# A change to a kernel

A Trainium2 kernel in Tile. Each change is traced through the code before it is run; then its result is given, and at the end why.

## The reference

~~~python
import numpy as np
def setup_inputs():
    batch, n_heads, seq_len, head_dim = 4, 8, 1024, 64
    return {
        "q": np.random.randn(batch, n_heads, seq_len, head_dim).astype(np.float32) * 0.1,
        "k": np.random.randn(batch, n_heads, seq_len, head_dim).astype(np.float32) * 0.1,
        "v": np.random.randn(batch, n_heads, seq_len, head_dim).astype(np.float32) * 0.1,
        "bias": np.random.randn(1, 1, seq_len, seq_len).astype(np.float32) * 0.1,
    }
def reference(q: np.ndarray, k: np.ndarray, v: np.ndarray, bias: np.ndarray) -> np.ndarray:
    head_dim = q.shape[-1]
    scale = 1.0 / np.sqrt(head_dim)
    scores = scale * np.matmul(q, k.transpose(0, 1, 3, 2))
    scores = scores + bias
    scores_max = np.max(scores, axis=-1, keepdims=True)
    attn = np.exp(scores - scores_max) / (np.sum(np.exp(scores - scores_max), axis=-1, keepdims=True) + 1e-8)
    return np.matmul(attn, v).astype(np.float32)
import numpy as _np_drawn
_drawn = setup_inputs
def setup_inputs():
    _np_drawn.random.seed(101306910)
    return _drawn()
~~~

## The kernel

This version passes the check below.

~~~python
from contextlib import ExitStack
import concourse.bass as bass
import concourse.tile as tile
from concourse import mybir
from concourse.masks import make_identity
from concourse._compat import with_exitstack
F32 = mybir.dt.float32
BF = mybir.dt.bfloat16
ACTF = mybir.ActivationFunctionType
ALU = mybir.AluOpType
I32, U16 = mybir.dt.int32, mybir.dt.uint16
@with_exitstack
def kernel_body(
    ctx: ExitStack,
    tc: tile.TileContext,
    q: bass.AP,
    k: bass.AP,
    v: bass.AP,
    bias: bass.AP,
    out: bass.AP,
):
    nc = tc.nc
    B, H, S, D = q.shape
    P = 128
    NCH = S // P
    D1 = D + 1
    NP = B * H // 2
    scale = 1.0 / (D ** 0.5)
    qf = q.rearrange("b (g t) (p c) d -> (b g) p t (c d)", t=2, p=P)
    kf = k.rearrange("b (g t) (p c) d -> (b g) p t (c d)", t=2, p=P)
    vf = v.rearrange("b (g t) (p c) d -> (b g) p t c d", t=2, p=P)
    of = out.rearrange("b h (p c) d -> p (b h) c d", p=P)
    bf_ = bias.rearrange("a b (p c) k -> p (a b c) k", p=P)
    GROUPS = (4, 6, 6)
    RING = 9
    NE = 9
    C0 = 3
    consts = ctx.enter_context(tc.tile_pool(name="consts", bufs=1))
    land = ctx.enter_context(tc.tile_pool(name="land", bufs=3))
    vland = ctx.enter_context(tc.tile_pool(name="vland", bufs=2))
    raw = ctx.enter_context(tc.tile_pool(name="raw", bufs=2))
    kq = ctx.enter_context(tc.tile_pool(name="kq", bufs=RING))
    ep = ctx.enter_context(tc.tile_pool(name="ep", bufs=NE))
    op = ctx.enter_context(tc.tile_pool(name="op", bufs=2))
    dp = ctx.enter_context(tc.tile_pool(name="dp", bufs=2))
    dy = ctx.enter_context(tc.tile_pool(name="dy", bufs=3))
    de = ctx.enter_context(tc.tile_pool(name="de", bufs=2))
    small = ctx.enter_context(tc.tile_pool(name="small", bufs=4))
    ps_s = ctx.enter_context(tc.tile_pool(name="ps_s", bufs=1, space=bass.MemoryType.PSUM))
    ps_x = ctx.enter_context(tc.tile_pool(name="ps_x", bufs=1, space=bass.MemoryType.PSUM))
    ident = consts.tile([P, P], BF)
    ident8 = consts.tile([P, P], BF)
    warm = consts.tile([P, 1], F32)
    sgn = consts.tile([P, 1], F32)
    qs = consts.tile([P, NCH, P], BF)
    qz = [consts.tile([P, NCH, P], BF, name=f"qz{x}") for x in range(2)]
    zeros = consts.tile([P, 512], BF)
    braw = consts.tile([P, NCH, S], BF)
    vall = consts.tile([P, 2 * NP, NCH, D1], BF)
    b0f = dp.tile([P, S], F32, name="df")
    q0f = dy.tile([P, S], I32, name="dy").bitcast(F32)[:, :2 * C0 * D].rearrange("p (t c d) -> p t c d", t=2, d=D)
    q0r = consts.tile([P, 2, NCH - C0, D], BF)
    k0f = dp.tile([P, S], F32, name="dt").rearrange("p (t c d) -> p t c d", t=2, d=D)
    places = [ps_s.tile([P, 2, 512], F32, name=f"pl{x}") for x in range(3)]
    slots = []
    batches = []
    first_pair, split_pair, group_of = set(), set(), {}
    pr0 = 0
    for g, n in enumerate(GROUPS):
        heads = list(range(2 * pr0, 2 * (pr0 + n)))
        rounds = []
        a = (len(heads) * 2 // 3 + 1) // 2 * 2
        tail = [(2, c, h, h == heads[a]) for c in (3, 4) for h in heads[a:]]
        assert len(tail) <= a
        middle = [[(0, 3, h, h == heads[0]), (1, 4, h, h == heads[0])] + tail[i:i + 1] for i, h in enumerate(heads[:a])]
        ends = [[[(x, c + x, h, h == heads[0] and (go or g == 0)) for x in range(3)] for h in heads]
                for go, c in enumerate((5, 0) if g % 2 else (0, 5))]
        rounds = ends[0] + middle + ends[1]
        first_pair.add(pr0)
        group_of[pr0] = g
        split_pair.add(heads[a] // 2)
        for i in range(0, len(rounds), 2):
            b = []
            for r in rounds[i:i + 2]:
                b += range(len(slots), len(slots) + len(r))
                slots += r
            batches.append(b)
        pr0 += n
    last = [s for s in batches[-1] if s >= len(slots) - len(rounds[-1])]
    batches[-1] = batches[-1][:-len(last)]
    batches.append(last)
    NS, NB = len(slots), len(batches)
    batch_of = {s: b for b, ss in enumerate(batches) for s in ss}
    assert sorted(x[1:3] for x in slots) == sorted((c, h) for c in range(NCH) for h in range(2 * NP))
    first_slot = {}
    last_slot = {}
    for s, x in enumerate(slots):
        first_slot.setdefault(x[2] // 2, s)
        last_slot[x[2] // 2] = s
    before = {}
    at_place = {}
    for s, x in enumerate(slots):
        before[s] = at_place.get(x[0])
        at_place[x[0]] = s
    dslots = set()
    may_d = [x[0] == 2 and 24 < s < NS - 18 and not any(y[3] for y in slots[s:s + 4]) for s, x in enumerate(slots)]
    raws, lands, arrs = {}, {}, {}
    def load_k(pr):
        lands[pr, 1] = t = land.tile([P, 2, NCH, D], BF, name="k16")
        nc.gpsimd.dma_start(out=t.rearrange("p t c d -> p t (c d)"), in_=kf[pr])
    def load_q(pr, cs):
        if pr == 0:
            lands[0, 0] = q0r
        elif (pr, 0) not in lands:
            lands[pr, 0] = land.tile([P, 2, NCH, D], BF, name="q16")
        to = lands[pr, 0] if pr == 0 else lands[pr, 0][:, :, cs, :]
        nc.gpsimd.dma_start(out=to.rearrange("p t c d -> p t (c d)"),
                            in_=qf[pr][:, :, cs.start * D:cs.stop * D])
    def side_by_side(pr, x, cs):
        n = cs.stop - cs.start
        raws[pr, x, cs.start] = t = raw.tile([P, NCH, 2, D], BF, name="qk"[x] + "r")
        nc.vector.tensor_copy(t[:, :n].rearrange("p c t d -> p t c d"), lands[pr, x][:] if pr == 0 else lands[pr, x][:, :, cs, :])
    def load_v(pr):
        if pr < GROUPS[0]:
            lands[pr, "v"] = vland.tile([P, 2, NCH, D], BF, name="v16")
            nc.gpsimd.dma_start(out=lands[pr, "v"].rearrange("p t c d -> p t (c d)"),
                                in_=vf[pr].rearrange("p t c d -> p t (c d)"))
            return
        for t in range(2):
            nc.gpsimd.dma_start(out=vall[:, 2 * pr + t, :, :D], in_=vf[pr, :, t])
    def arrays(pr):
        if pr not in arrs:
            t = {x: kq.tile([P, NCH, P], BF, name=x) for x in (("ko", "ke", "qo", "qe") if pr else ("ko", "qo"))}
            if pr in split_pair:
                t["qs"] = qs
            if pr in first_pair:
                t["qz"] = qz[group_of[pr] % 2]
            arrs[pr] = t
        return arrs[pr]
    def linked(pr):
        return pr + 1 < NP
    def transposes(pr, which, c0, n, tag, px=None, at=0, to=None):
        if px is None:
            px = ps_x.tile([P, n, P], BF, tag=tag, name="px")
        for c in range(at, to or n):
            nc.tensor.transpose(px[:, c, :], raws[pr, which, c0][:, c].rearrange("p t d -> p (t d)"), ident[:])
        return px
    def copy_out(pr, which, c0, n, px):
        t = arrays(pr)
        cs = slice(c0, c0 + n)
        if which:
            nc.vector.tensor_copy(t["ko"][:, cs, :], px[:])
        else:
            nc.vector.tensor_scalar(t["qo"][:, cs, :], px[:], sgn[:], None, op0=ALU.mult)
    def double(pr, which, c0, n, part, w):
        t = arrays(pr)
        cs = slice(c0, c0 + n)
        rows = slice(D, P) if part == 1 else slice(0, D)
        to = arrays(pr + 1) if part == 1 else t
        if which:
            w.tensor_copy(to["ke"][rows, cs, :], t["ko"][rows, cs, :])
        else:
            w.tensor_scalar(to[("qe", "qe", "qs", "qz")[part]][rows, cs, :], t["qo"][rows, cs, :], -1.0, 1.0,
                            op0=ALU.mult, op1=ALU.mult)
    def parts(pr, which):
        return ([0] if pr else []) + ([1] if linked(pr) else []) + (
            [] if which else [2] * (pr in split_pair) + [3] * (pr in first_pair))
    def operands(s):
        x, c, h, start = slots[s]
        pr = h // 2
        t = arrs[pr]
        if start:
            return t["ko"], t["qz"] if pr in first_pair else t["qs"]
        return (t["ko"], t["qo"]) if h % 2 else (t["ke"], t["qe"])
    def fill_half(s, b, what):
        x, c, h, start = slots[s]
        kk, qq = operands(s)
        for i in range(4):
            kc = 4 * b + i
            to = places[x][:, b, i * P:(i + 1) * P]
            if what == "b":
                nc.tensor.matmul(to, braw[:, c, :].rearrange("p (kp kc) -> p kc kp", kc=NCH)[:, kc, :], ident8[:],
                                 start=i == 0, stop=False, skip_group_check=True)
            else:
                nc.tensor.matmul(to, kk[:, kc, :], qq[:, c, :], start=False, stop=True, skip_group_check=True)
    def fill(s):
        for what in "bs" if slots[s][3] else "s":
            for b in range(2):
                fill_half(s, b, what)
    etile = {}
    def exp(s):
        etile[s] = ep.tile([P, NCH, P], BF, name="E")
        e = etile[s].rearrange("p (b c) q -> p b (c q)", b=2)
        n = 1 if s == 0 else 2
        for i in range(0, 2, n):
            nc.scalar.activation(e[:, i:i + n].rearrange("p b x -> p (b x)"),
                                 places[slots[s][0]][:, i:i + n].rearrange("p b x -> p (b x)"), ACTF.Exp, scale=scale)
    G, Q, V = 2.1636577, 0.079166021, 8.3923227
    LOG2E = 1.4426950408889634
    N = NCH * P
    def d_steps(s):
        t = {}
        w = nc.vector
        def fixed():
            t["y"] = dy.tile([P, N], I32, name="dy")
            t["lo"] = t["y"].bitcast(U16).rearrange("p (q w) -> p q w", w=2)[:, :, 0]
            w.tensor_scalar(t["y"][:], places[slots[s][0]].rearrange("p b x -> p (b x)"), scale * LOG2E * 65536.0,
                            127.0 * 65536.0, op0=ALU.mult, op1=ALU.add)
        def frac():
            t["f"] = dp.tile([P, N], F32, name="df")
            w.tensor_scalar(t["f"][:], t["lo"], G / 65536.0, None, op0=ALU.mult)
        def roots():
            t["t"] = dp.tile([P, N], F32, name="dt")
            w.scalar_tensor_tensor(t["t"][:], t["f"][:], -G, t["f"][:], op0=ALU.add, op1=ALU.mult)
        def rest():
            w.scalar_tensor_tensor(t["f"][:], t["t"][:], Q, t["f"][:], op0=ALU.mult, op1=ALU.add)
        def curve():
            w.scalar_tensor_tensor(t["t"][:], t["f"][:], V, t["t"][:], op0=ALU.add, op1=ALU.mult)
        def last():
            etile[s] = de.tile([P, NCH, P], BF, name="de")
            w.scalar_tensor_tensor(etile[s].bitcast(U16).rearrange("p c q -> p (c q)"), t["y"][:], 1.0 / 512.0, t["t"][:],
                                   op0=ALU.mult, op1=ALU.add)
        return [(1140, fixed), (605, frac), (1135, roots), (1135, rest), (1135, curve), (1135, last)]
    bank = {}
    def av(s, b, tag):
        if b not in bank:
            bank[b] = [ps_x.tile([P, 7, D1], F32, tag=tag, name="po"), []]
        po, units = bank[b]
        j = len(units)
        units.append(s)
        h = slots[s][2]
        for kc in range(NCH):
            nc.tensor.matmul(po[:, j, :], etile[s][:, kc, :], vall[:, h, kc, :], start=j == 0 and kc == 0,
                             stop=kc == NCH - 1, skip_group_check=True)
    def evac(b):
        po, units = bank[b]
        n = len(units)
        rs = small.tile([P, 7, 1], F32, name="rs")
        nc.vector.reciprocal(rs[:, :n, :], po[:, :n, D:D1])
        ob = op.tile([P, 7, D], F32, name="ob")
        nc.vector.tensor_tensor(ob[:, :n, :], po[:, :n, :D], rs[:, :n, :].to_broadcast([P, n, D]), op=ALU.mult)
        stores = []
        j = 0
        while j < n:
            x, c, h, start = slots[units[j]]
            i = j + 1
            while i < n and slots[units[i]][1:3] == (c + i - j, h):
                i += 1
            stores.append((of[:, h, c:c + i - j, :], ob[:, j:i, :]))
            j = i
        return stores
    with tc.manual_schedule():
        half = NCH // 2
        nc.sync.dma_start(out=q0f[:], in_=qf[0][:, :, :C0 * D].rearrange("p t (c d) -> p t c d", d=D))
        nc.scalar.dma_start(out=b0f[:], in_=bf_[:, 0, :])
        for i in range(2):
            nc.sync.dma_start(out=k0f[:, :, i * half:(i + 1) * half].rearrange("p t c d -> p t (c d)"),
                              in_=kf[0][:, :, i * half * D:(i + 1) * half * D])
        nc.vector.memset(zeros[:], 0.0)
        nc.vector.memset(warm[:], 0.0)
        nc.vector.memset(sgn[:D, :], -1.0)
        nc.vector.memset(sgn[D:, :], 1.0)
        nc.scalar.activation(warm[:], warm[:], ACTF.Exp)
        make_identity(nc, ident[:])
        nc.gpsimd.memset(qz[0][D:, :, :], 0.0)
        nc.gpsimd.memset(qs[D:, :, :], 0.0)
        first, rest = slice(0, C0), slice(C0, NCH)
        for c in (1, 2):
            nc.gpsimd.dma_start(out=braw[:, c, :], in_=bf_[:, c, :])
        load_k(1)
        load_q(1, first)
        load_v(0)
        load_k(2)
        load_q(2, first)
        load_v(1)
        load_k(3)
        load_q(3, first)
        nc.gpsimd.dma_start(out=braw[:, 3, :], in_=bf_[:, 3, :])
        for i in range(10):
            nc.tensor.matmul(places[2][:, 0, :], zeros[:, :P], zeros[:], start=True, stop=True)
        qr0 = raws[0, 0, 0] = consts.tile([P, C0, 2, D], BF, name="qr0")
        kr0 = [raw.tile([P, NCH, 2, D], BF, name="kr") for i in range(2)]
        raws[0, 1, 0], raws[0, 1, half] = kr0
        t0 = arrays(0)
        nc.vector.memset(vall[:, :, :, D:D1], 1.0)
        nc.vector.memset(qz[1][D:, :, :], 0.0)
        nc.vector.tensor_scalar(ident8[:], ident[:], 1.0 / scale, None, op0=ALU.mult)
        nc.vector.tensor_copy(qr0.rearrange("p c t d -> p t c d"), q0f[:])
        nc.vector.tensor_copy(kr0[0][:, :half].rearrange("p c t d -> p t c d"), k0f[:, :, :half])
        nc.scalar.copy(braw[:, 0, :], b0f[:])
        nc.scalar.copy(kr0[1][:, :half].rearrange("p c t d -> p t c d"), k0f[:, :, half:])
        pq = transposes(0, 0, 0, C0, "xa")
        pk = transposes(0, 1, 0, half, "xb")
        nc.vector.tensor_scalar(t0["qz"][:D, :C0, :], pq[:D], 1.0, None, op0=ALU.mult)
        copy_out(0, 1, 0, half, pk)
        copy_out(0, 0, 0, C0, pq)
        for i in range(2):
            fill_half(0, i, "b")
        fill_half(0, 0, "s")
        copy_out(0, 1, half, half, transposes(0, 1, half, half, "xb"))
        fill_half(0, 1, "s")
        double(0, 1, 0, NCH, 1, nc.vector)
        double(0, 0, 0, C0, 1, nc.vector)
        load_q(0, rest)
        load_v(2)
        load_q(3, rest)
        nc.gpsimd.dma_start(out=braw[:, 4, :], in_=bf_[:, 4, :])
        load_q(1, rest)
        load_q(2, rest)
        load_v(3)
        for c in range(5, NCH):
            nc.gpsimd.dma_start(out=braw[:, c, :], in_=bf_[:, c, :])
        FILL, AV = 450, 265
        L_PE, L_ACT, L_DVE = 205, 210, 140
        EXP = 906
        ISSUE, COPY = 70, 4000
        T0 = 7400.0
        bias_at = {0: T0, 1: 8300, 2: 9700, 3: 20800, 4: 25600, 5: 30500, 6: 32000, 7: 33500}
        land_at = {(1, 1, 0): 11300, (1, 0, 0): 12100, (2, 1, 0): 15200, (2, 0, 0): 15800, (3, 1, 0): 18700,
                   (3, 0, 0): 19300, (0, 0, C0): 21700, (3, 0, C0): 24200, (1, 0, C0): 26600, (2, 0, C0): 27600}
        v_at, vland_at = {}, {0: 13600, 1: 17200, 2: 23200, 3: 29200}
        t_dma = 33500
        t_pe, t_act, t_dve, t_pool = T0, T0, T0, T0 + 20000
        filled, used = {0: T0 + L_PE}, {}
        av_done = {}
        e_at = {}
        x_free = {"xa": T0, "xb": T0}
        ready = {("ko", 0): T0, ("qo", 0, 0): T0, ("qz", 0, 0): T0, ("qe1", 1, 0): T0 + 800, ("ke1", 1): T0 + 800}
        raw_at = {}
        q_items = [(p, 0, 0, C0) for p in range(1, GROUPS[0])] + [(p, 0, C0, NCH - C0) for p in (0, 3, 1, 2)]
        q_items += [(p, 0, 0, NCH) for p in range(GROUPS[0], NP)]
        k_items = [(p, 1, 0, NCH) for p in range(1, NP)]
        n1 = GROUPS[0] - 1
        pieces = [y for x in zip(k_items[:n1], q_items[:n1]) for y in x] + q_items[n1:n1 + GROUPS[0]]
        pieces += [y for x in zip(k_items[n1:], q_items[n1 + GROUPS[0]:]) for y in x]
        need_at = {}
        for p, which, c0, n in pieces:
            need_at[p, which, c0] = min(s for s, x in enumerate(slots) if x[2] // 2 == p and (c0 == 0 or x[1] >= c0))
        queue = {x: [s for s, y in enumerate(slots) if y[0] == x] for x in range(3)}
        queue[0].pop(0)
        next_fill, next_act = 1, 0
        avq = list(range(NS))
        acts = [0]
        dav = []
        dve_q = []
        b_tag = {}
        half_done = []
        waiting, free_lands, loads = [], set(), list(range(GROUPS[0], NP))
        sp_q, t_sp = [], T0
        AHEAD = 60
        DEP = 115
        ROOM = 5000
        MARGIN = 250
        WINDOW = 4
        def part(pr, c):
            return C0 if pr < GROUPS[0] and c >= C0 else 0
        def keys(s):
            x, c, h, start = slots[s]
            pr = h // 2
            if start:
                return [("ko", pr), ("qz" if pr in first_pair else "qs", pr, part(pr, c))]
            if h % 2:
                return [("ko", pr), ("qo", pr, part(pr, c))]
            return [("ke", pr), ("ke1", pr), ("qe", pr, part(pr, c)), ("qe1", pr, part(pr - 1, c))]
        def arrange(pr, which, c0, n):
            if (pr, which, c0) not in land_at:
                waiting.append((pr, which, c0, n))
                return
            urgent = need_at[pr, which, c0] - next_fill < 12
            cost = 90 + 40 * n
            def run(t2):
                side_by_side(pr, which, slice(c0, c0 + n))
                raw_at[pr, which, c0] = t2 + cost + L_DVE
                if which == 0 and c0 + n == NCH:
                    free_lands.add(pr)
                    while loads and loads[0] - 3 in free_lands:
                        load(loads.pop(0), t2)
            dve_q.append((land_at[pr, which, c0], 0 if urgent else 2, cost, run))
        def load(pr, t):
            load_k(pr)
            load_q(pr, slice(0, NCH))
            land_at[pr, 1, 0] = dma(pool(t, 750), 1800)
            land_at[pr, 0, 0] = dma(pool(t, 750), 1800)
            for p in [pr - 1] * (pr > GROUPS[0]) + [pr] * (pr + 1 == NP):
                load_v(p)
                v_at[p] = dma(pool(0, 1900), 4800)
            for x in [x for x in waiting if x[0] == pr]:
                waiting.remove(x)
                arrange(*x)
        def move_v(pr):
            def run(t2):
                nc.vector.tensor_copy(vall[:, 2 * pr:2 * pr + 2, :, :D], lands[pr, "v"][:])
                v_at[pr] = t2 + 340 + L_DVE
            dve_q.append((vland_at[pr], 0.3, 340, run))
        def dma(at, cost):
            nonlocal t_dma
            t_dma = max(t_dma, at) + cost
            return t_dma + 2500
        def doubles(pr, which, c0, n, t2, urgent):
            for x in parts(pr, which):
                key = (("ke", "ke1")[x], pr + (x == 1)) if which else (("qe", "qe1", "qs", "qz")[x], pr + (x == 1), c0)
                if which and pr >= GROUPS[0]:
                    sp_q.append((t2 + L_DVE, lambda t3, x=x, key=key: copy_k(pr, x, key, t3)))
                elif which or urgent:
                    cost = 90 + 38 * n
                    def run(t3, x=x, key=key, cost=cost):
                        double(pr, which, c0, n, x, nc.vector)
                        ready[key] = t3 + cost + L_DVE
                    dve_q.append((t2, 0.2 if urgent else 2, cost, run))
                else:
                    double(pr, which, c0, n, x, nc.gpsimd)
                    pool(t2)
                    ready[key] = pool(0, 125 * n + 100) + 300
        def copy_k(pr, x, key, t):
            rows = slice(D, P) if x else slice(0, D)
            nc.sync.dma_start(out=arrays(pr + x)["ke"][rows], in_=arrs[pr]["ko"][rows])
            ready[key] = t + COPY
        def get(key):
            return ready.get(key)
        def act_free(s=None):
            t = t_act
            for j in range(next_act, len(acts)):
                t = max(t, filled[acts[j]]) + EXP
                if acts[j] == s:
                    break
            return t
        def fill_ready(s):
            p = before[s]
            t = 0.0
            if p is not None:
                if p in used:
                    t = used[p]
                elif p in filled and p not in dslots:
                    t = act_free(p) + L_ACT
                else:
                    return None
            for key in keys(s):
                if get(key) is None:
                    return None
                t = max(t, get(key))
            if slots[s][3]:
                if slots[s][1] not in bias_at:
                    return None
                t = max(t, bias_at[slots[s][1]])
            return t
        def pe_cands():
            out = []
            for x in range(3):
                if not queue[x] or queue[x][0] > next_fill + WINDOW:
                    continue
                s = queue[x][0]
                r = fill_ready(s)
                if r is not None and (before[s] is None or before[s] in used):
                    cost = FILL * (2 if slots[s][3] else 1)
                    def do(t, s=s, x=x, cost=cost):
                        nonlocal next_fill
                        fill(s)
                        filled[s] = t + cost + L_PE
                        queue[x].pop(0)
                        next_fill = min([y[0] for y in queue.values() if y], default=NS)
                        if may_d[s] and backlog(t) < ROOM:
                            dslots.add(s)
                            avq.remove(s)
                            start_d(s)
                        else:
                            acts.append(s)
                    out.append((max(t_pe, r), cost, do, 0, s))
            if avq:
                s = avq[0]
                b = batch_of[s]
                if s in e_at and slots[s][2] // 2 in v_at:
                    r = max(e_at[s], v_at[slots[s][2] // 2])
                    tag = b_tag.get(b)
                    if tag is None:
                        f, tag = min((x_free[y], y) for y in x_free)
                        r = max(r, f)
                    if r < 1e11:
                        def do(t, s=s, b=b, tag=tag):
                            b_tag[b] = tag
                            x_free[tag] = 1e12
                            av(s, b, tag)
                            avq.pop(0)
                            av_done[s] = t + AV
                            rest = [y for y in avq if batch_of[y] == b]
                            if not rest:
                                while dav and dav[0][0] <= t + AV + 300 and len(bank[b][1]) < 7:
                                    y = dav.pop(0)[1]
                                    av(y, b, tag)
                                    t += AV
                                close(b, tag, t + AV + L_PE)
                        out.append((max(t_pe, r), AV, do, 1, 0))
            elif dav:
                r, s = dav[0]
                f, tag = min((x_free[y], y) for y in x_free)
                r = max(r, f)
                if r < 1e11:
                    def do(t, s=s, tag=tag):
                        dav.pop(0)
                        x_free[tag] = 1e12
                        av(s, NB + s, tag)
                        close(NB + s, tag, t + AV + L_PE)
                    out.append((max(t_pe, r), AV, do, 1, 0))
            if pieces:
                pr, which, c0, n = pieces[0]
                need = need_at[pr, which, c0]
                ring = pr + 1 - RING
                lag = len([s for s in avq[:NE] if s in e_at])
                if ((pr, which, c0) in raw_at and next_fill >= need - AHEAD and (ring < 0 or last_slot[ring] < next_fill)
                        and (lag < 6 or need - next_fill < 8 or half_done)):
                    f, tag = half_done[0] if half_done else min((x_free[y], y) for y in x_free)
                    r = max(f, raw_at[pr, which, c0])
                    to = n if half_done else (n + 1) // 2
                    cost = (n // 2 if half_done else to) * 56
                    urgent = need - next_fill < 12
                    if r < 1e11:
                        def begin(t, pr=pr, which=which, c0=c0, n=n, tag=tag, to=to):
                            px = transposes(pr, which, c0, n, tag, to=to)
                            x_free[tag] = 1e12
                            half_done[:] = [(t, tag), px, to]
                        def end(t, pr=pr, which=which, c0=c0, n=n, tag=tag, cost=cost):
                            pieces.pop(0)
                            px = transposes(pr, which, c0, n, tag, px=half_done[1], at=half_done[2])
                            half_done.clear()
                            items = k_items if which else q_items
                            i = items.index((pr, which, c0, n)) + 2
                            if i < len(items):
                                arrange(*items[i])
                            def run(t2):
                                copy_out(pr, which, c0, n, px)
                                done = t2 + 60 * n + 150
                                x_free[tag] = done + L_DVE
                                if which:
                                    ready["ko", pr] = done + L_DVE
                                else:
                                    ready["qo", pr, c0] = done + L_DVE
                                doubles(pr, which, c0, n, done, urgent)
                            dve_q.append((t + cost + L_PE, 0 if urgent else 2, 60 * n + 150, run))
                        out.append((max(t_pe, r), cost, end if half_done else begin, 2 if next_fill < need - 9 else 0.5, 0))
            return out
        def pool(at, cost=0):
            nonlocal t_pool
            t_pool = max(t_pool, at) + cost
            return t_pool
        def close(b, tag, t):
            units = bank[b][1]
            cost = 230 + 120 + 67 * len(units)
            def run(t2):
                for to, of_ in evac(b):
                    sp_q.append((t2 + cost + L_DVE, lambda t3, to=to, of_=of_: nc.sync.dma_start(out=to, in_=of_)))
                x_free[tag] = t2 + cost + L_DVE
            dve_q.append((t, 1, cost, run))
        chains, d_wait = [], []
        def backlog(t):
            x = max(0, t_dve - t) + sum(y[2] for y in dve_q if y[0] < t + 3000 and y[1] < 3)
            return x + sum(sum(y[0] for y in c) for c in chains) / 2 + sum(sum(y[0] for y in c[1:]) for r, s, c in d_wait) / 2
        def start_d(s):
            steps = d_steps(s)
            def first(t):
                steps[0][1]()
                used[s] = t + steps[0][0] + L_DVE
                d_wait.append((t + steps[0][0] + DEP, s, steps))
                next_chain(t)
            dve_q.append((filled[s], 0.5, steps[0][0], first))
        def next_chain(t):
            if d_wait and len(chains) < 2:
                r, s, steps = d_wait.pop(0)
                chains.append(steps[1:])
                step(s, chains[-1], max(r, t))
        def step(s, left, t):
            cost = left[0][0]
            def run(t2):
                left.pop(0)[1]()
                if left:
                    step(s, left, t2 + cost + DEP)
                    return
                dav.append((t2 + cost + L_DVE, s))
                chains[:] = [x for x in chains if x is not left]
                next_chain(t2 + cost)
            dve_q.append((t, 3, cost, run))
        def pe_pick():
            c = pe_cands()
            if not c:
                return None
            fills = [x for x in c if x[3] == 0]
            others = [x for x in c if x[3] != 0]
            now = [x for x in fills if x[0] <= t_pe]
            if now:
                return min(now, key=lambda x: x[4])
            limit = 1e12
            r = [y for y in (fill_ready(z[0]) for z in queue.values() if z and z[0] <= next_fill + WINDOW) if y is not None]
            if r:
                limit = max(min(r), act_free() - FILL - L_PE - MARGIN)
            ok = [x for x in others if x[0] + x[1] <= limit]
            return min(ok + fills, key=lambda x: (x[0], x[3])) if ok + fills else None
        def dve_pick():
            if not dve_q:
                return None
            best = min(dve_q, key=lambda x: (max(x[0], t_dve), x[1]))
            start = max(best[0], t_dve)
            if best[1] >= 3:
                soon = [x for x in dve_q if x[1] < 3 and x[0] < start + 350]
                if soon:
                    best = min(soon, key=lambda x: (x[0], x[1]))
            return best
        for pr in range(GROUPS[0]):
            move_v(pr)
        for x in k_items[:2] + q_items[:2]:
            arrange(*x)
        while next_fill < NS or next_act < len(acts) or avq or dav or dve_q or sp_q:
            c = []
            if next_act < len(acts):
                s = acts[next_act]
                if next_act < NE or acts[next_act - NE] in av_done:
                    r = max(t_act, filled[s], av_done[acts[next_act - NE]] if next_act >= NE else 0)
                    c.append((r, 0))
            d = dve_pick()
            if d:
                c.append((max(t_dve, d[0]), 1))
            p = pe_pick()
            if p:
                c.append((p[0], 2))
            if sp_q:
                o = min(sp_q, key=lambda x: x[0])
                c.append((max(t_sp, o[0]), 3))
            if not c:
                p = min(pe_cands(), key=lambda x: x[0])
                c.append((p[0], 2))
            t, who = min(c)
            if who == 0:
                s = acts[next_act]
                exp(s)
                t_act = t + EXP
                next_act += 1
                used[s] = e_at[s] = t_act + L_ACT
            elif who == 1:
                dve_q.remove(d)
                t_dve = t + d[2]
                d[3](t)
            elif who == 3:
                sp_q.remove(o)
                t_sp = t + ISSUE
                o[1](t)
            else:
                t_pe = t + p[1]
                p[2](t)
_INS = ['q', 'k', 'v', 'bias']
_OUTS = [((4, 8, 1024, 64), 'float32')]
def kernel(**inputs):
    import numpy as _np
    import concourse.bacc as _bacc
    import concourse.tile as _tile
    from concourse import mybir as _mybir
    from concourse.bass_utils import run_bass_kernel_spmd as _run
    nc = _bacc.Bacc("TRN2", target_bir_lowering=False, num_devices=1)
    arrays, args = {}, []
    for name in _INS:
        a = _np.ascontiguousarray(inputs[name])
        if a.dtype.kind in "iu":
            a = a.astype(_np.int64)
        arrays[f"in_{name}_dram"] = a
        args.append(nc.dram_tensor(f"in_{name}_dram", a.shape, _mybir.dt.from_np(a.dtype), kind="ExternalInput").ap())
    for i, (shape, dtype) in enumerate(_OUTS):
        dt = _mybir.dt.from_np(_np.dtype(dtype))
        args.append(nc.dram_tensor(f"out_{i}_dram", shape, dt, kind="ExternalOutput").ap())
    with _tile.TileContext(nc) as tc:
        kernel_body(tc, *args)
    r = _run(nc, [arrays], core_ids=[0])
    got = tuple(r.results[0][f"out_{i}_dram"] for i in range(len(_OUTS)))
    return got[0]
~~~

## The check

Each version is built for the chip and then run in the instruction-level simulator with its race detector on. The run must end, and the outputs must be finite and agree with the reference within bounds. A version can fail by a data race, a semaphore race, a deadlock, NaN or inf, wrong values, a read of memory that it has not written, or a refusal by the build. The simulator fills memory that was never written with NaN and refuses most reads of bytes that still belong to an earlier tile. Tile gives a tile its slot at its first write; tiles of one tag take their slots in the order in which the code first writes them, while other ready work may be reordered; a deadlock over slots is found when the kernel is built. The race detector takes semaphore waits and drains, with what follows from them, as order. Queue order serves between TensorE's matmuls and transposes, except in the row-tile case below; on another engine it does not order a compute instruction's write after an earlier compute instruction's read, whatever the distance. It also counts as data races, when nothing orders them, two engines on one PSUM bank and 32-partition quadrant, reads included; two matmuls from different row tiles of one tiling mode into one bank and quadrant; and two Pool instructions in which different Q7 cores both read or both write the same 16 partitions, the cores being counted from each operand's start partition. A wait on an engine's compute instruction covers its earlier compute instructions. Most reads of SBUF or PSUM bytes last written under another tensor's name are refused, padding included.

## Change 1, to the kernel above

~~~diff
--- before.py
+++ after.py
@@ -188,13 +188,12 @@
             for b in range(2):
                 fill_half(s, b, what)
     etile = {}
-    def exp(s):
-        etile[s] = ep.tile([P, NCH, P], BF, name="E")
+    def exp(s, i=0, n=2):
+        if i == 0:
+            etile[s] = ep.tile([P, NCH, P], BF, name="E")
         e = etile[s].rearrange("p (b c) q -> p b (c q)", b=2)
-        n = 1 if s == 0 else 2
-        for i in range(0, 2, n):
-            nc.scalar.activation(e[:, i:i + n].rearrange("p b x -> p (b x)"),
-                                 places[slots[s][0]][:, i:i + n].rearrange("p b x -> p (b x)"), ACTF.Exp, scale=scale)
+        nc.scalar.activation(e[:, i:i + n].rearrange("p b x -> p (b x)"),
+                             places[slots[s][0]][:, i:i + n].rearrange("p b x -> p (b x)"), ACTF.Exp, scale=scale)
     G, Q, V = 2.1636577, 0.079166021, 8.3923227
     LOG2E = 1.4426950408889634
     N = NCH * P
@@ -291,14 +290,18 @@
         nc.scalar.copy(kr0[1][:, :half].rearrange("p c t d -> p t c d"), k0f[:, :, half:])
         pq = transposes(0, 0, 0, C0, "xa")
         pk = transposes(0, 1, 0, half, "xb")
+        pk2 = places[2].bitcast(BF)[:, 1, :half * P].rearrange("p (c x) -> p c x", x=P)
         nc.vector.tensor_scalar(t0["qz"][:D, :C0, :], pq[:D], 1.0, None, op0=ALU.mult)
         copy_out(0, 1, 0, half, pk)
-        copy_out(0, 0, 0, C0, pq)
         for i in range(2):
             fill_half(0, i, "b")
+        transposes(0, 1, half, half, None, px=pk2)
+        copy_out(0, 1, half, half, pk2)
+        copy_out(0, 0, 0, C0, pq)
         fill_half(0, 0, "s")
-        copy_out(0, 1, half, half, transposes(0, 1, half, half, "xb"))
+        exp(0, 0, 1)
         fill_half(0, 1, "s")
+        exp(0, 1, 1)
         double(0, 1, 0, NCH, 1, nc.vector)
         double(0, 0, 0, C0, 1, nc.vector)
         load_q(0, rest)
@@ -310,20 +313,20 @@
         load_v(3)
         for c in range(5, NCH):
             nc.gpsimd.dma_start(out=braw[:, c, :], in_=bf_[:, c, :])
-        FILL, AV = 450, 265
+        FILL, BIAS, AV = 452, 500, 274
         L_PE, L_ACT, L_DVE = 205, 210, 140
         EXP = 906
         ISSUE, COPY = 70, 4000
-        T0 = 7400.0
-        bias_at = {0: T0, 1: 8300, 2: 9700, 3: 20800, 4: 25600, 5: 30500, 6: 32000, 7: 33500}
-        land_at = {(1, 1, 0): 11300, (1, 0, 0): 12100, (2, 1, 0): 15200, (2, 0, 0): 15800, (3, 1, 0): 18700,
-                   (3, 0, 0): 19300, (0, 0, C0): 21700, (3, 0, C0): 24200, (1, 0, C0): 26600, (2, 0, C0): 27600}
-        v_at, vland_at = {}, {0: 13600, 1: 17200, 2: 23200, 3: 29200}
-        t_dma = 33500
-        t_pe, t_act, t_dve, t_pool = T0, T0, T0, T0 + 20000
-        filled, used = {0: T0 + L_PE}, {}
+        T0 = 8600.0
+        bias_at = {0: T0, 1: max(T0, 8100), 2: 9300, 3: 19400, 4: 24000, 5: 28700, 6: 30300, 7: 31900}
+        land_at = {(1, 1, 0): 10500, (1, 0, 0): 11100, (2, 1, 0): 13700, (2, 0, 0): 14300, (3, 1, 0): 17700,
+                   (3, 0, 0): 18000, (0, 0, C0): 20200, (3, 0, C0): 22300, (1, 0, C0): 24800, (2, 0, C0): 25600}
+        v_at, vland_at = {}, {0: 12500, 1: 15600, 2: 21400, 3: 27400}
+        t_dma = 31900
+        t_pe, t_act, t_dve, t_pool = T0, 9300.0, 9400.0, 27400
+        filled, used = {0: T0}, {0: 9300 + L_ACT}
         av_done = {}
-        e_at = {}
+        e_at = {0: used[0]}
         x_free = {"xa": T0, "xb": T0}
         ready = {("ko", 0): T0, ("qo", 0, 0): T0, ("qz", 0, 0): T0, ("qe1", 1, 0): T0 + 800, ("ke1", 1): T0 + 800}
         raw_at = {}
@@ -338,7 +341,7 @@
             need_at[p, which, c0] = min(s for s, x in enumerate(slots) if x[2] // 2 == p and (c0 == 0 or x[1] >= c0))
         queue = {x: [s for s, y in enumerate(slots) if y[0] == x] for x in range(3)}
         queue[0].pop(0)
-        next_fill, next_act = 1, 0
+        next_fill, next_act = 1, 1
         avq = list(range(NS))
         acts = [0]
         dav = []
@@ -379,11 +382,11 @@
         def load(pr, t):
             load_k(pr)
             load_q(pr, slice(0, NCH))
-            land_at[pr, 1, 0] = dma(pool(t, 750), 1800)
-            land_at[pr, 0, 0] = dma(pool(t, 750), 1800)
+            land_at[pr, 1, 0] = dma(pool(t, 750), 1400)
+            land_at[pr, 0, 0] = dma(pool(t, 750), 1400)
             for p in [pr - 1] * (pr > GROUPS[0]) + [pr] * (pr + 1 == NP):
                 load_v(p)
-                v_at[p] = dma(pool(0, 1900), 4800)
+                v_at[p] = dma(pool(0, 1900), 2400)
             for x in [x for x in waiting if x[0] == pr]:
                 waiting.remove(x)
                 arrange(*x)
@@ -394,19 +397,19 @@
             dve_q.append((vland_at[pr], 0.3, 340, run))
         def dma(at, cost):
             nonlocal t_dma
-            t_dma = max(t_dma, at) + cost
-            return t_dma + 2500
+            t_dma = max(t_dma + cost, at + 4700)
+            return t_dma + 200
         def doubles(pr, which, c0, n, t2, urgent):
             for x in parts(pr, which):
                 key = (("ke", "ke1")[x], pr + (x == 1)) if which else (("qe", "qe1", "qs", "qz")[x], pr + (x == 1), c0)
                 if which and pr >= GROUPS[0]:
                     sp_q.append((t2 + L_DVE, lambda t3, x=x, key=key: copy_k(pr, x, key, t3)))
                 elif which or urgent:
-                    cost = 90 + 38 * n
+                    cost = 130 + 38 * n
                     def run(t3, x=x, key=key, cost=cost):
                         double(pr, which, c0, n, x, nc.vector)
                         ready[key] = t3 + cost + L_DVE
-                    dve_q.append((t2, 0.2 if urgent else 2, cost, run))
+                    dve_q.append((t2, (0.2, 0.4, 0.4, 0.2)[x] if urgent else 2, cost, run))
                 else:
                     double(pr, which, c0, n, x, nc.gpsimd)
                     pool(t2)
@@ -451,14 +454,14 @@
                 s = queue[x][0]
                 r = fill_ready(s)
                 if r is not None and (before[s] is None or before[s] in used):
-                    cost = FILL * (2 if slots[s][3] else 1)
+                    cost = FILL + BIAS * bool(slots[s][3])
                     def do(t, s=s, x=x, cost=cost):
                         nonlocal next_fill
                         fill(s)
                         filled[s] = t + cost + L_PE
                         queue[x].pop(0)
                         next_fill = min([y[0] for y in queue.values() if y], default=NS)
-                        if may_d[s] and backlog(t) < ROOM:
+                        if may_d[s] and backlog(t) < ROOM and len(open_d) < 3:
                             dslots.add(s)
                             avq.remove(s)
                             start_d(s)
@@ -506,7 +509,7 @@
                 ring = pr + 1 - RING
                 lag = len([s for s in avq[:NE] if s in e_at])
                 if ((pr, which, c0) in raw_at and next_fill >= need - AHEAD and (ring < 0 or last_slot[ring] < next_fill)
-                        and (lag < 6 or need - next_fill < 8 or half_done)):
+                        and (lag < 4 or need - next_fill < 8 or half_done)):
                     f, tag = half_done[0] if half_done else min((x_free[y], y) for y in x_free)
                     r = max(f, raw_at[pr, which, c0])
                     to = n if half_done else (n + 1) // 2
@@ -527,14 +530,14 @@
                                 arrange(*items[i])
                             def run(t2):
                                 copy_out(pr, which, c0, n, px)
-                                done = t2 + 60 * n + 150
+                                done = t2 + 60 * n + (140 if which else 300)
                                 x_free[tag] = done + L_DVE
                                 if which:
                                     ready["ko", pr] = done + L_DVE
                                 else:
                                     ready["qo", pr, c0] = done + L_DVE
                                 doubles(pr, which, c0, n, done, urgent)
-                            dve_q.append((t + cost + L_PE, 0 if urgent else 2, 60 * n + 150, run))
+                            dve_q.append((t + cost + L_PE, 0 if urgent else 2, 60 * n + (140 if which else 300), run))
                         out.append((max(t_pe, r), cost, end if half_done else begin, 2 if next_fill < need - 9 else 0.5, 0))
             return out
         def pool(at, cost=0):
@@ -549,12 +552,13 @@
                     sp_q.append((t2 + cost + L_DVE, lambda t3, to=to, of_=of_: nc.sync.dma_start(out=to, in_=of_)))
                 x_free[tag] = t2 + cost + L_DVE
             dve_q.append((t, 1, cost, run))
-        chains, d_wait = [], []
+        chains, d_wait, open_d = [], [], set()
         def backlog(t):
             x = max(0, t_dve - t) + sum(y[2] for y in dve_q if y[0] < t + 3000 and y[1] < 3)
             return x + sum(sum(y[0] for y in c) for c in chains) / 2 + sum(sum(y[0] for y in c[1:]) for r, s, c in d_wait) / 2
         def start_d(s):
             steps = d_steps(s)
+            open_d.add(s)
             def first(t):
                 steps[0][1]()
                 used[s] = t + steps[0][0] + L_DVE
@@ -574,9 +578,11 @@
                     step(s, left, t2 + cost + DEP)
                     return
                 dav.append((t2 + cost + L_DVE, s))
+                dav.sort()
+                open_d.discard(s)
                 chains[:] = [x for x in chains if x is not left]
                 next_chain(t2 + cost)
-            dve_q.append((t, 3, cost, run))
+            dve_q.append((t, 3 if len(left) > 1 else 4, cost, run))
         def pe_pick():
             c = pe_cands()
             if not c:
@@ -585,6 +591,9 @@
             others = [x for x in c if x[3] != 0]
             now = [x for x in fills if x[0] <= t_pe]
             if now:
+                due = [x for x in others if x[3] == 0.5 and x[0] <= t_pe]
+                if due and act_free() - FILL - L_PE - MARGIN > t_pe + due[0][1]:
+                    return due[0]
                 return min(now, key=lambda x: x[4])
             limit = 1e12
             r = [y for y in (fill_ready(z[0]) for z in queue.values() if z and z[0] <= next_fill + WINDOW) if y is not None]
@@ -593,9 +602,10 @@
             ok = [x for x in others if x[0] + x[1] <= limit]
             return min(ok + fills, key=lambda x: (x[0], x[3])) if ok + fills else None
         def dve_pick():
-            if not dve_q:
+            can = [x for x in dve_q if x[1] < 4 or len(dav) < 2]
+            if not can:
                 return None
-            best = min(dve_q, key=lambda x: (max(x[0], t_dve), x[1]))
+            best = min(can, key=lambda x: (max(x[0], t_dve), x[1]))
             start = max(best[0], t_dve)
             if best[1] >= 3:
                 soon = [x for x in dve_q if x[1] < 3 and x[0] < start + 350]
@@ -609,7 +619,9 @@
         while next_fill < NS or next_act < len(acts) or avq or dav or dve_q or sp_q:
             c = []
             if next_act < len(acts):
-                s = acts[next_act]
+                s = min(x for x in acts[next_act:] if filled[x] <= max(t_act, filled[acts[next_act]]))
+                acts.remove(s)
+                acts.insert(next_act, s)
                 if next_act < NE or acts[next_act - NE] in av_done:
                     r = max(t_act, filled[s], av_done[acts[next_act - NE]] if next_act >= NE else 0)
                     c.append((r, 0))
~~~

### Trace

1. The hunks in order.
- `exp(s, i=0, n=2)`: allocates the tag `E` tile only at `i == 0`, and issues one activation.
- Prologue: `pk2`, a BF view of bank 1 of `places[2]`, replaces the second use of tag `xb`. `copy_out(0, 0, 0, C0, pq)` moves down. `exp(0, 0, 1)` and `exp(0, 1, 1)` are issued there.
- Planner constants: times, `e_at = {0: ...}`, `used = {0: ...}`, `next_act = 1`.
- `load`, `dma`, `doubles`: costs and DVE priorities.
- Fill cost; a cap `len(open_d) < 3` on DVE-exp slots.
- `lag < 4`; `copy_out` costs.
- `open_d`, `dav.sort()`, and priority 4 for the last step of a chain.
- `pe_pick` may prefer a due transpose; `dve_pick` holds priority 4 unless `len(dav) < 2`.
- The main loop reorders `acts`.

2. Geometry of `pk2`. `places[2]` is `[P, 2, 512]` F32, 4096 bytes, two banks. As BF the last dimension becomes 1024, and `[:, 1, :512]` is the first 1024 bytes of bank 1. The rearrange gives `[P, 4, 128]`, indexed with c = 0..3 by `transposes(0, 1, half, half, None, px=pk2)`. `px` is not None, so no tile with tag None is requested. Input `kr0[1]` and output are both BF, which a transpose needs. Each output run is 128 elements from a 256-byte multiple, so the two-slot writing of 2-byte transposes that the Trainium skill's PSUM page describes lands every element at its own address.

3. Does anyone else own bank 1 of `places[2]` then? The ten warm-up matmuls write only `places[2][:, 0, :]`, bank 0 of that tile, and they give the tile its slot. The first fill of place 2 is slot 2: group 0 has `ends[0]` with c = 0, so slot 2 is (2, 2, 0, True). It is issued in the main loop, after `copy_out(0, 1, half, half, pk2)`. The view belongs to the same tile, so the DVE read precedes that later PE write by a tracked dependency. The name is the tile's own too, as with `etile[s].bitcast(U16)`, which DVE writes and PE reads unbitcast.

4. Are the accumulate bits right after the transposes? Slot 2 carries `start`, so `fill_half(2, 1, "b")` issues its i = 0 matmul with `start=True`, clearing bank 1 over all four quadrants. The matmuls with i = 1..3 find clear bits and overwrite, then the scores add. The PSUM page states this bank-wide clearing; no transpose residue survives.

5. Slot 0 in the prologue. `fill_half(0, 0, "b")` and `fill_half(0, 1, "b")` write both banks of `places[0]` from `braw[:, 0, :]`, written earlier by the scalar copy of `b0f`. `operands(0)` gives `ko` and `qz[0]`. Bank 0 scores need `ko` chunks 0..3, written by `copy_out(0, 1, 0, half, pk)`, and `qz` chunk 0: lower rows by the DVE `tensor_scalar`, upper rows by the Pool memset. Bank 1 scores need chunks 4..7, written by the copy from `pk2`, issued before. `exp(0, 0, 1)` reads bank 0 while PE fills bank 1: different banks, no conflict.

6. Does moving the `pq` copy leave `qo` unwritten? Its readers are `double(0, 0, 0, C0, 1, nc.vector)` and later non-start fills, both issued afterwards. `pq` still sits in `xa`, which nothing reuses before that copy.

7. Is slot 0 handled twice or lost? `acts = [0]` with `next_act = 1` means the loop never calls `exp(0)`. `e_at[0]` lets `avq[0] = 0` go ahead once `move_v(0)` has set `v_at[0]`. `used[0]` lets slot 3, the next in place 0, be filled. `etile[0]` exists, both halves written.

8. The `E` ring of 9 under reordered `acts`. The chosen s is the smallest among those filled in time; the filter always includes `acts[next_act]`, so `min` has an argument. Entries below `next_act` never move, so `acts[next_act - NE]` is the tile nine allocations earlier, and its AV must have been issued first. At `next_act = 9` that is slot 0. A refill of a place still needs `before[s] in used`, which is set only after its exp has been issued. Picking the smaller slot brings exp order closer to AV order, so the ring is not filled with slots behind an absent one.

9. DVE chains against their rings. `dy` has 3 slots; `open_d` is at most 2 before a new slot joins, so 3 open at once, and `last()` reads `y` before `open_d.discard(s)`. Could a younger chain finish first and leave a ring slot held? `last` at priority 4 may be passed by a younger chain's priority 3 steps, but when both reach 4 and are ready the older entry comes first in `dve_q`, and `min` keeps the first among equals. Completion thus stays in order. `df` and `dt` have 2 slots, and `chains` holds at most 2. `b0f`, `k0f` and `q0f` are read out in the prologue.

10. The `de` ring of 2: `last()` runs only with `len(dav) < 2`, so at most one earlier `de` tile lacks its AV. `dav` gets increasing times from one DVE clock, so the sort leaves allocation order. Can the hold starve? `dav` is drained at batch ends and, once `avq` is empty, by the `elif dav` branch; D slots are not in `avq`, so ordinary AVs do not wait for them.

11. Can a batch remain open? A place-2 slot is the last in a batch such as slots 0..5, and if it became a D slot after all its partners had been issued, the bank would never close. That needs its fill to come after the previous slot's AV. The fill of place 2 normally runs about a round ahead of exp, and the cap on `open_d` only reduces D slots. The times cannot be run through fully by hand, so a small doubt stays here.

12. Remaining planner changes: `lag < 4` holds transposes longer but `need - next_fill < 8` reopens them; a due transpose in `pe_pick` is a candidate already checked. Costs alter order only, and cross-engine waits are generated by dependencies, not by these times.

13. Weighing. Riskiest is `pk2` inside `places[2]`; the copy from `pk2`, issued before slot 2's fill, and that fill's `start=i == 0` close it. The ring rules are tightened by `open_d` and `len(dav) < 2`. What remains is a planner stall in step 11, possible but not shown. The forecast is that the version passes.

Verdict before the run: it passes the check (chance of passing: 85 in 100).

### Result

The version passed the check.

## Why change 1 passed

A near version deadlocked:

~~~text
DeadlockException: Deadlock detected!
Tile k16_1607 (needed by I-1608, InstDMACopy from kernel.py::110) is waiting for a slot of tag 'k16' (without tag= or offset=, a tile's tag is its name) of pool 'land' (bufs=3); all of that tag's slots are held by k16_1004, k16_1104, k16_723.
Tile dy_1340 (needed by I-1341, InstTensorScalarPtr from kernel.py::207) is waiting for a slot of tag 'dy' (without tag= or offset=, a tile's tag is its name) of pool 'dy' (bufs=3); all of that tag's slots are held by dy_1038, dy_1219, dy_1275.
If the tiles on a line above must be live at the same time, raise bufs= for their tag or give some of them another tag.
[cut]
~~~

From that version to this one (the hunks that bear on the fault; 13 others are left out):

~~~diff
--- before.py
+++ after.py
@@ -350,5 +353,5 @@
         AHEAD = 60
         DEP = 115
-        ROOM = 10000
+        ROOM = 5000
         MARGIN = 250
         WINDOW = 4
@@ -459,5 +462,5 @@
                         queue[x].pop(0)
                         next_fill = min([y[0] for y in queue.values() if y], default=NS)
-                        if may_d[s] and backlog(t) < ROOM:
+                        if may_d[s] and backlog(t) < ROOM and len(open_d) < 3:
                             dslots.add(s)
                             avq.remove(s)
@@ -550,5 +553,5 @@
                 x_free[tag] = t2 + cost + L_DVE
             dve_q.append((t, 1, cost, run))
-        chains, d_wait = [], []
+        chains, d_wait, open_d = [], [], set()
         def backlog(t):
             x = max(0, t_dve - t) + sum(y[2] for y in dve_q if y[0] < t + 3000 and y[1] < 3)
@@ -556,4 +559,5 @@
         def start_d(s):
             steps = d_steps(s)
+            open_d.add(s)
             def first(t):
                 steps[0][1]()
@@ -575,7 +579,9 @@
                     return
                 dav.append((t2 + cost + L_DVE, s))
+                dav.sort()
+                open_d.discard(s)
                 chains[:] = [x for x in chains if x is not left]
                 next_chain(t2 + cost)
-            dve_q.append((t, 3, cost, run))
+            dve_q.append((t, 3 if len(left) > 1 else 4, cost, run))
         def pe_pick():
             c = pe_cands()
@@ -594,7 +603,8 @@
             return min(ok + fills, key=lambda x: (x[0], x[3])) if ok + fills else None
         def dve_pick():
-            if not dve_q:
+            can = [x for x in dve_q if x[1] < 4 or len(dav) < 2]
+            if not can:
                 return None
-            best = min(dve_q, key=lambda x: (max(x[0], t_dve), x[1]))
+            best = min(can, key=lambda x: (max(x[0], t_dve), x[1]))
             start = max(best[0], t_dve)
             if best[1] >= 3:
~~~

The place most easily broken is the `dy` ring, three slots. `fixed()` writes a `dy` tile at priority 0.5, and only `last()` reads it for the final time, on the same VectorE queue. If a fourth `fixed()` is placed before the oldest `last()`, it waits for a slot that a later instruction of its own queue must free.

The near version's message shows this: `dy_1340` is wanted by an `InstTensorScalarPtr`, the kind `fixed()` issues, while three `dy` tiles hold the ring. That version has `ROOM = 10000` and no `open_d`. By the code, one chain's later steps sum to 5145, of which `backlog` counts half; three untouched chains give about 7717, under 10000 but over 5000. The `k16` line is likely downstream, its `side_by_side` copies stuck behind on VectorE.

Here `len(open_d) < 3` admits at most three unfinished slots, and `open_d.discard(s)` follows the issue of `last()`. The hold on priority 4 by `len(dav) < 2` protects the two `de` slots in turn. The kernel before the change has no cap; `ROOM = 5000` likely kept it safe. Whether the cap or the hold on priority 4 alone suffices is not run. The rule is slot release in issue order, from the message and the code.

On a chip. No chip run of this version is shown, and a pass in the simulator leaves that open.

The trace in hindsight. Step 9 decided it: it counts three open slots against three `dy` buffers, the count that the near version exceeded, and also checks that chains finish in order. Step 12 is false where it says "Costs alter order only": `backlog(t)` sums those costs and decides which slots enter `dslots`, so they also move work from ScalarE to VectorE. Step 11's example "slots 0..5" cannot arise, since `may_d` needs `24 < s`; its general doubt, a batch left open, rested on times not run through, and the pass settles it for this schedule. Step 8 is too narrow where it says that `used` is set only after the exp has been issued: for a D slot `first` sets it after `fixed()`, and no exp is issued. Step 13 ranks `pk2` as riskiest, while the near run points to the ring.

To carry over. When a hand-made schedule admits work by an estimated backlog, count the tiles that can be open between first write and last read against `bufs`, and look for a hard cap released only after the last reader is issued.
